# A change to a kernel

A Trainium2 kernel in Tile. Each change is traced through the code before it is run; then its result is given, and at the end why.

## The inputs

From the reference program:

~~~python
D_MODEL = 1024
BATCH = 1
SEQ = 1024
DEPTH = 1
DEC_BATCH = 8
DEC_SEQ = 1
PAST_LEN = 8192
PAGE_SIZE = 128
MIX_WIDTH = 2 * D_MODEL
CONV_CH = MIX_WIDTH // 2
CONV_GROUPS = 16
SHORT_CONV_W = 3
SSM_CH = MIX_WIDTH - CONV_CH
SSM_HEAD_DIM = 64
SSM_HEADS = SSM_CH // SSM_HEAD_DIM
SSM_GROUPS = 2
SSM_STATE = 128
SSM_CONV_W = 4
SSM_CHUNK = 128
XBC_CH = SSM_CH + 2 * SSM_GROUPS * SSM_STATE
IN_COLS = 3 * CONV_CH + SSM_CH + XBC_CH + SSM_HEADS
D_FF = 4 * D_MODEL
ALPHA = (2 * DEPTH) ** 0.25
BETA = (8 * DEPTH) ** -0.25
LN_EPS = 1e-5
RMS_EPS = 1e-5
kernel_name = 'hymba_style_shortconv_mamba2_deepnorm_adaln_step'
_first_inputs = setup_inputs
_narrow_inputs = setup_inputs
~~~

The reference program's inputs, by name, type and shape:

~~~text
x_prompt: float32 [1, 1024, 1024]
x_sample: float32 [8, 1, 1024]
state_conv: float32 [1, 8, 2, 1024]
state_ssm_conv: float32 [1, 8, 3, 1536]
state_ssm: float32 [1, 8, 16, 64, 128]
c_prompt: float32 [1, 1024]
c_sample: float32 [8, 1024]
w_ada: float32 [1, 1024, 6144]
b_ada: float32 [1, 6144]
w_in: float32 [1, 1024, 5648]
conv_w: float32 [1, 3, 1024]
conv_norm_w: float32 [1, 1024]
ssm_conv_w: float32 [1, 4, 1536]
ssm_conv_b: float32 [1, 1536]
dt_bias: float32 [1, 16]
a_log: float32 [1, 16]
d_skip: float32 [1, 16]
ssm_norm_w: float32 [1, 1024]
w_out: float32 [1, 2048, 1024]
ln1_g: float32 [1, 1024]
ln1_b: float32 [1, 1024]
w_up: float32 [1, 1024, 4096]
w_down: float32 [1, 4096, 1024]
ln2_g: float32 [1, 1024]
ln2_b: float32 [1, 1024]
~~~

## The kernel

This version passes the check below. Lines that stand in the diff are not repeated here, as marked.

~~~python
from contextlib import ExitStack
import numpy as np
import concourse.bacc as bacc
import concourse.bass as bass
import concourse.tile as tile
from concourse import mybir
from concourse.bass_utils import run_bass_kernel_spmd
F32 = mybir.dt.float32
F32R = mybir.dt.float32r
AF = mybir.ActivationFunctionType
ALU = mybir.AluOpType
PSUM = bass.MemoryType.PSUM
DRAM = bass.MemoryType.DRAM
P = 128
D = 1024
TP = 1024
NS = 8
T = TP + NS
NB = 3
BW = T // NB
KD = D // P
HEADS = 16
HD = 64
NST = 128
DFF = 4096
EPS = 1e-5
ALPHA = 2.0 ** 0.25
V_CONVW = 0
V_CNORM = V_CONVW + 24
V_SCW = V_CNORM + 8
V_SCB = V_SCW + 48
V_DSK = V_SCB + 12
V_SNORM = V_DSK + 8
V_G1 = V_SNORM + 8
V_B1 = V_G1 + 8
V_G2 = V_B1 + 8
V_B2 = V_G2 + 8
# ... lines 38 to 44 stand in the diff
def blk(ap, lo, hi):
    return ap[:, lo * BW:hi * BW].rearrange("p (b n) -> p b n", n=BW)
def build(tc, ctx, a):
    nc = tc.nc
    dma = nc.sync.dma_start
    act = nc.scalar.activation
    ts = nc.vector.tensor_scalar
    tt = nc.vector.tensor_tensor
    stt = nc.vector.scalar_tensor_tensor
    mm = nc.tensor.matmul
# ... lines 55 to 61 stand in the diff
        uid[0] += 1
        return f"{s}_{uid[0]}"
    def slab(tag, dt=F32):
        return sp.tile([P, T], dt, tag=tag, name=nm(tag), bufs=SLOTS.get(tag, 1))
    def tmp(w=T):
# ... lines 67 to 94 stand in the diff
        stt(y, w, 1.5, y, op0=ALU.add, op1=ALU.mult)
    def vc(base, j):
        return vec[:, base + j:base + j + 1]
    def wsplit(src, w=1024, tags=None):
        def part(tag, dt):
            if tags is None:
                return sp.tile([P, w], dt, tag=tag, name=nm(tag), bufs=2)
            tag = tags["raw whi wlo".split().index(tag)]
            return sp.tile([P, w], dt, tag=tag, name=nm(tag), bufs=SLOTS.get(tag, 1))
        raw = part("raw", F32)
        dma(raw, src)
        hi = part("whi", F32R)
        nc.scalar.copy(hi, raw)
        lo = part("wlo", F32R)
        tt(lo, raw, hi, op=ALU.subtract)
        return hi, lo
    order = [("win", m) for m in [40, 41, 42, 43] + list(range(32, 40))]
    for j in range(8):
        order += [("win", 8 + j), ("win", 16 + j), ("win", j)]
    order += [("win", 24 + j) for j in range(8)]
    order += [("wout", 0, m) for m in range(8)]
    resident = {}
    for b in range(NB):
        for m in range(8):
            if b and m % 2 == 0:
                continue
            order.append(("wout", 1, m) + ((("raw", f"S{m}", f"S{m + 1}"),) if m % 2 == 0 else ()))
    for f in range(NFA):
        order += [("wup", 4 * f + i) for i in range(4)] + [("wda", f, mp) for mp in range(4)]
    spare = [f"U{i}" for i in range(8, 14)] + ["C0", "C1", "C2", "C3", "G", "G"]
    for f in range(NFB):
        order += [("wup", 4 * NFA + 6 * f + i) for i in range(6)]
        for m in range(8):
            tags = ("raw", spare[2 * m - 4], spare[2 * m - 3])
            order.append(("wdb", f, m) + ((tags,) if f == NFB - 1 and m > 1 else ()))
    ahead = []
    def prefetch():
        if order:
            name, *ix = order.pop(0)
            tags = ix.pop() if isinstance(ix[-1], tuple) else None
            src = a[name]
            for i in ix:
                src = src[i]
            ahead.append(((name, *ix), wsplit(src, 768 if name == "wdb" else 1024, tags)))
    def weights(*key):
        if not ahead:
            prefetch()
        got, w = ahead.pop(0)
        assert got == key, (got, key)
        prefetch()
        return w
    def split(src, thi, tlo):
        nc.scalar.copy(thi, src)
        tt(tlo, src, thi, op=ALU.subtract)
    def cols(ap, b):
        return ap[:, b * BW:(b + 1) * BW]
    def term(ps, w, x, i, n, b):
        ko, xh, xl = x
        w_h, w_l = (t[:, ko * P:(ko + 1) * P] for t in w)
        for q, (wt, xt) in enumerate(((w_h, xh), (w_h, xl), (w_l, xh))):
            mm(ps[:, :BW], wt, cols(xt, b), start=(i == 0 and q == 0), stop=(i == n - 1 and q == 2))
    def product(w, ks, evac, blocks=range(NB)):
        for b in blocks:
            ps = psm()
# ... lines 159 to 225 stand in the diff
    sct = const("sct", (P, 8 * NS * 2))
# ... lines 227 to 240 stand in the diff
        nc.gpsimd.memset(t[:, 0:taps - 1], 0.0)
        body = t[:, taps - 1:taps - 1 + T]
        tail = t[:, taps - 1 + T:w].rearrange("p (b k) -> p b k", k=taps)
        return t, w, body, tail
    def convolve(t, w, taps, tail, state, wt, out_p, out_s):
        nc.gpsimd.tensor_copy(tail[:, :, 0:taps - 1], state)
# ... lines 247 to 253 stand in the diff
        nc.gpsimd.tensor_copy(out_s, tail[:, :, 1:taps])
        first = taps - 1 + T
        nc.gpsimd.tensor_copy(r[:, TP:T], r[:, first:first + NS * taps].rearrange("p (b k) -> p b k", k=taps)[:, :, 0]
                              if first + NS * taps <= n else
                              r[:, first:first + (NS - 1) * taps + 1:taps])
        return r
    sst4 = sst.rearrange("p (i b k) -> p i b k", i=12, k=3)
    sct4 = sct.rearrange("p (i b k) -> p i b k", i=8, k=2)
    def xbc(i, dst):
        t, w, body, tail = padded(4)
# ... lines 264 to 288 stand in the diff
    for b in range(NB):
        pd = psm()
        for k in range(KD):
            for q, x in enumerate((uh[k], ul[k])):
                mm(pd[:32, :BW], wds[:, k, :], cols(x, b), start=(k == 0 and q == 0), stop=(k == KD - 1 and q == 1))
# ... lines 294 to 381 stand in the diff
    def hview(ap):
        return ap.rearrange("p (h d) -> p h d", d=HD)
    def ssd_pre(c):
        sl = slice(c * P, (c + 1) * P)
        xg = [sp.tile([P, 2, 512], F32, tag="xg", name=nm("xg"), bufs=2) for _ in range(2)]
        pc = pss()
        for g in range(2):
            mm(pc[:, g * P:(g + 1) * P], bc[g][:, sl], bc[2 + g][:, sl], start=True, stop=True)
        cbm = sp.tile([P, 2, P], F32, tag="cbm", name=nm("cbm"))
        tt(cbm, pc[:, :2 * P].rearrange("p (g s) -> p g s", s=P), tri.unsqueeze(1).to_broadcast([P, 2, P]), op=ALU.mult)
        pb = pss()
        for g in range(2):
            nc.tensor.transpose(pb[:, g * P:(g + 1) * P], bc[g][:, sl], ident)
        bt = sp.tile([P, 2 * P], F32, tag="bt", name=nm("bt"))
        nc.scalar.copy(bt, pb[:, :2 * P])
        Gs = []
        for g in range(2):
            G = sp.tile([P, 8, P], F32, tag="G", name=nm("G"), bufs=2)
            for q in range(2):
# ... lines 401 to 410 stand in the diff
                    mm(o, lowr, dl.rearrange("p h s -> p (h s)"), start=False, stop=True)
                act(G[:, 4 * q:4 * q + 4, :].rearrange("p h s -> p (h s)"), pg, AF.Exp)
            tt(G, G, cbm[:, g].unsqueeze(1).to_broadcast([P, 8, P]), op=ALU.mult)
            px = pss()
            for i in range(4):
                nc.tensor.transpose(px[:, i * P:(i + 1) * P], xs[4 * g + i][:, sl], ident)
            tt(hview(xg[g][:, 0]), hview(px), heads(dt0, c, g), op=ALU.mult)
            tt(hview(xg[g][:, 1]), hview(px), heads(e2, c, g), op=ALU.mult)
            Gs.append(G)
        return xg, bt, Gs
    def ssd_main(c, pre):
        sl = slice(c * P, (c + 1) * P)
        xg, bt, Gs = pre
        yt = sp.tile([P, D], F32, tag="yt", name=nm("yt"))
        for g in range(2):
            gs = slice(g * 512, (g + 1) * 512)
            if c:
                po = pss()
                mm(po, bc[2 + g][:, sl], st[:, gs], start=True, stop=True)
                tt(hview(yt[:, gs]), hview(po), heads(e1, c, g), op=ALU.mult)
            py = pss()
            for h in range(8):
                mm(py[:, h * HD:(h + 1) * HD], Gs[g][:, h, :], xg[g][:, 0, h * HD:(h + 1) * HD], start=True, stop=True)
            if c:
                tt(yt[:, gs], yt[:, gs], py, op=ALU.add)
            else:
                nc.scalar.copy(yt[:, gs], py)
            pst = pss()
            mm(pst, bt[:, g * P:(g + 1) * P], xg[g][:, 1], start=True, stop=True)
            if c:
                tt(hview(st[:, gs]), hview(st[:, gs]), heads(e3, c, g), op=ALU.mult)
# ... lines 442 to 447 stand in the diff
                nc.tensor.transpose(pt[:, i * P:(i + 1) * P], yt[:, g * 512 + i * P:g * 512 + (i + 1) * P], ident)
            for i in range(4):
                x = xs[4 * g + i][:, sl]
                stt(x, x, vc(V_DSK, 4 * g + i), pt[:, i * P:(i + 1) * P], op0=ALU.mult, op1=ALU.add)
    ycd = [dp.tile([P, T], F32, tag=f"ycd{j}", name=f"ycd{j}") for j in range(8)]
    def stat(dst, w, src, n, b0=0, b1=NB):
        for b in range(b0, b1):
            c = slice(b * BW, (b + 1) * BW)
            pn = pss()
            mm(pn[:, :BW], w, src[:, c], start=True, stop=True)
            act(dst[:, c], pn[:, :BW], AF.Identity, bias=eps, scale=1.0 / n)
    def gated(j):
        gc = tmp()
# ... lines 461 to 467 stand in the diff
    def gated_norm(j, y):
        sq = tmp()
# ... lines 470 to 492 stand in the diff
        return [slab(t, F32R) for t in tags]
    kc = []
    def conv_operand(k):
        y = tmp()
        dma(y, ycd[k])
        h, l = pair(early[k] if k < 4 else (f"U{2 * k}", f"U{2 * k + 1}"))
        split(y, h, l)
        kc.append((k, h, l))
    for g in range(2):
        for j in range(4 * g, 4 * g + 4):
            sz = tmp()
            project(24 + j, lambda b, ps: act(cols(sz, b), ps, AF.Silu))
            if 2 <= j < 6:
                conv_operand(j - 2)
            tt(xs[j], xs[j], sz, op=ALU.mult)
            if j % 4 == 0:
                acc = slab("yc")
                act(acc, xs[j], AF.Square)
            else:
                act(sz, xs[j], AF.Square)
                nc.gpsimd.tensor_tensor(acc, acc, sz, op=ALU.add)
        if g:
            for k in range(4, 8):
# ... lines 516 to 526 stand in the diff
        stt(dst[:, lo:hi], ps[:, :hi - lo], mod[:, row + m, 0:1], dst[:, lo:hi], op0=ALU.mult, op1=ALU.add)
        if b == NB - 1:
            gs = sp.tile([P, NS], F32, tag="gs", name=nm("gs"))
            tt(gs, ps[:, hi - lo:], mod[:, row + m, 1:9], op=ALU.mult)
            tt(dst[:, TP:T], dst[:, TP:T], gs, op=ALU.add)
    for m in range(8):
        dma(x1[m], a["xT"][m])
        act(x1[m], x1[m], AF.Copy, scale=ALPHA)
        product(weights("wout", 0, m), kc, lambda b, ps: gate_add(x1[m], ps, M_G1, m, b))
    ks = []
    for k in range(8):
        h, l = pair(("yc", "yc") if k == 0 else early[k - 1] if k < 5 else (f"U{2 * k - 2}", f"U{2 * k - 1}"))
        split(xs[k], h, l)
        ks.append((k, h, l))
    class Norm:
        def __init__(self, x, tags):
            self.x = x
            self.base, self.s, self.q = [slab(t) for t in tags]
        def add(self, m, b0, b1):
# ... lines 546 to 573 stand in the diff
            rsqrt(self.q[:, c], w[:, c], tmp()[:, c])
        def apply(self, m, b0, b1):
            c = slice(b0 * BW, b1 * BW)
            x = self.x[m]
            tt(x[:, c], x[:, c], self.base[:, c], op=ALU.subtract)
            tt(x[:, c], x[:, c], self.q[:, c], op=ALU.mult)
    va = mod[:, M_SC2:M_SC2 + 8, :]
    vb = mod[:, M_SH2:M_SH2 + 8, :]
    vw = tmp(72).rearrange("p (k c) -> p k c", c=9)
    g1b = vec[:, V_G1:V_G1 + 8].unsqueeze(2).to_broadcast([P, 8, 9])
    b1b = vec[:, V_B1:V_B1 + 8].unsqueeze(2).to_broadcast([P, 8, 9])
    tt(vw, va, b1b, op=ALU.mult)
    tt(vb, vb, vw, op=ALU.add)
    tt(va, va, g1b, op=ALU.mult)
    agb = cp.tile([P, 16], F32, tag="agb", name="agb")
    ts(agb, vec[:, V_G1:V_G1 + 16], ALPHA, None, op0=ALU.mult)
    ln1 = Norm(x1, ("st", "U14", "U15"))
    vh = [h for _, h, _ in ks]
    vl = [l for _, _, l in ks]
    def normed(k, b):
        c = slice(b * BW, (b + 1) * BW)
        cpr = slice(b * BW, min((b + 1) * BW, TP))
        ln1.apply(k, b, b + 1)
        v = tmp()
        act(v[:, cpr], x1[k][:, cpr], AF.Identity, scale=va[:, k, 0:1], bias=vb[:, k, 0:1])
        if b == NB - 1:
# ... lines 600 to 605 stand in the diff
        for m in range(8):
            if b == 0 or m % 2:
                wo[m] = weights("wout", 1, m)
            product(wo[m], ks, lambda b, ps: gate_add(x1[m], ps, M_G1, m, b), (b,))
# ... lines 610 to 618 stand in the diff
    def hidden_start(i):
        nonlocal hn
        h, l = pair(ht[hn % len(ht)])
        hn += 1
        r = tmp()
        def evac(b, ps):
            x = cols(r, b)
            act(x, ps, AF.Relu)
            tt(x, x, x, op=ALU.mult)
            split(x, cols(h, b), cols(l, b))
        return weights("wup", i), evac, (h, l)
    def hidden(i):
        w, evac, hl = hidden_start(i)
        product(w, kv, evac)
        return hl
    for f in range(NFA):
        kh = []
        if f == 0:
            two = [hidden_start(i) for i in range(2)]
            for b in range(NB):
                for w, evac, _ in two:
                    product(w, kv, evac, (b,))
            kh = [t[2] for t in two]
        kh += [hidden(4 * f + i) for i in range(len(kh), 4)]
        for mp in range(4):
            w = weights("wda", f, mp)
            for m in (2 * mp, 2 * mp + 1):
                product(w, [(4 * (m % 2) + i, h, l) for i, (h, l) in enumerate(kh)],
                        lambda b, ps: gate_add(x1[m], ps, M_G2, m, b))
    for f in range(NFB):
        kh = [hidden(4 * NFA + 6 * f + i) for i in range(6)]
        kf = [(i, h, l) for i, (h, l) in enumerate(kh)]
        if f < NFB - 1:
            for m in range(8):
                product(weights("wdb", f, m), kf, lambda b, ps: gate_add(x1[m], ps, M_G2, m, b))
            continue
        ln2 = Norm(x1, ("xg", "xg", "yc"))
# ... lines 656 to 662 stand in the diff
            for m in range(8):
                if b == 0:
                    wd.append(weights("wdb", f, m))
                product(wd[m], kf, lambda b, ps: gate_add(x1[m], ps, M_G2, m, b), (b,))
                ln2.add(m, b, b + 1)
                if b:
                    output(m, b - 1)
            ln2.finish(b, b + 1)
        for m in range(8):
            output(m, NB - 1)
_OUT = {
    "o_y": (8, P, T),
    "o_ncp": (P, 8, 2),
    "o_ncs": (P, 8, NS, 2),
    "o_nsp": (P, 12, 3),
    "o_nss": (P, 12, NS, 3),
    "o_st": (P, D),
    "o_ssm": (8, P, NS, NST),
}
def kernel(**inputs):
    g = {k: np.asarray(v) for k, v in inputs.items()}
    c_ = np.ascontiguousarray
    f32 = np.float32
    def cols(v):
        return v.reshape(-1, P).T
    a = {}
    a["xT"] = c_(np.concatenate([g["x_prompt"][0], g["x_sample"][:, 0]], 0).T).reshape(KD, P, T)
    cc = np.concatenate([g["c_prompt"], g["c_sample"]], 0)
    a["cT"] = c_(cc.reshape(9, KD, P).transpose(2, 1, 0)).reshape(P, 72)
    wa = g["w_ada"][0]
    order = []
    for q in range(4):
        order.append(np.concatenate([wa[:, 256 * q:256 * q + 256], wa[:, D + 256 * q:D + 256 * q + 256]], 1))
    for n in range(4, 12):
        order.append(wa[:, 512 * n:512 * n + 512])
    wa = np.stack(order)
    a["wada"] = c_(wa.reshape(12, 4, 2, P, 512).transpose(0, 1, 3, 2, 4)).reshape(12, 4, P, 1024)
    wi = g["w_in"][0]
    a["win"] = c_(wi[:, :44 * P].reshape(KD, P, 44, P).transpose(2, 1, 0, 3)).reshape(44, P, 1024)
    a["wdt"] = c_(wi[:, 44 * P:].reshape(KD, P, 16).transpose(1, 0, 2)).reshape(P, 128)
    a["wout"] = c_(g["w_out"][0].reshape(2, 8, P, 8, P).transpose(0, 3, 2, 1, 4)).reshape(2, 8, P, 1024)
    a["wup"] = c_(g["w_up"][0].reshape(KD, P, 32, P).transpose(2, 1, 0, 3)).reshape(32, P, 1024)
    wd, cut = g["w_down"][0], 4 * NFA * P
    a["wda"] = c_(wd[:cut].reshape(NFA, 4, P, 4, 2, P).transpose(0, 3, 2, 4, 1, 5)).reshape(NFA, 4, P, 1024)
    a["wdb"] = c_(wd[cut:].reshape(NFB, 6, P, 8, P).transpose(0, 3, 2, 1, 4)).reshape(NFB, 8, P, 768)
    a["vec"] = c_(np.concatenate(
        [cols(g["conv_w"][0].reshape(-1)), cols(g["conv_norm_w"][0]), cols(g["ssm_conv_w"][0].reshape(-1)),
         cols(g["ssm_conv_b"][0]), cols(np.repeat(g["d_skip"][0], HD)), cols(g["ssm_norm_w"][0]),
         cols(g["ln1_g"][0]), cols(g["ln1_b"][0]), cols(g["ln2_g"][0]), cols(g["ln2_b"][0]),
         cols(g["b_ada"][0])], 1))
    row = np.concatenate([g["dt_bias"][0], g["a_log"][0]])
    both = np.stack([g["dt_bias"][0], g["a_log"][0]], 1)
    a["dtv"] = c_(np.concatenate([np.broadcast_to(row, (P, 32)), np.tile(both, (8, 1))], 1))
    a["sct"] = c_(g["state_conv"][0].reshape(NS, 2, 8, P).transpose(3, 2, 0, 1)).reshape(P, -1)
    a["sst"] = c_(g["state_ssm_conv"][0].reshape(NS, 3, 12, P).transpose(3, 2, 0, 1)).reshape(P, -1)
    a["ssm"] = c_(g["state_ssm"][0].reshape(NS, 8, P, NST).transpose(1, 2, 0, 3))
    i, j = np.arange(P)[:, None], np.arange(P)[None, :]
    a["tri"] = (i <= j).astype(f32)
    a["low"] = (i > j).astype(f32)
# ... lines 722 to 728 stand in the diff
    for n, s in _OUT.items():
        aps[n] = nc.dram_tensor(n, s, F32, kind="ExternalOutput").ap()
    with tile.TileContext(nc) as tc:
        with ExitStack() as ctx:
            build(tc, ctx, aps)
    r = run_bass_kernel_spmd(nc, [{"in_" + n: v for n, v in a.items()}], core_ids=[0]).results[0]
    y = r["o_y"].reshape(D, T).T
    return (
        c_(y[:TP]).reshape(1, TP, D),
        c_(y[TP:]).reshape(NS, 1, D),
        c_(r["o_ncp"].transpose(2, 1, 0)).reshape(1, 1, 2, D),
        c_(r["o_nsp"].transpose(2, 1, 0)).reshape(1, 1, 3, 12 * P),
        c_(r["o_st"].T).reshape(1, 1, HEADS, HD, NST),
        c_(r["o_ncs"].transpose(2, 3, 1, 0)).reshape(1, NS, 2, D),
        c_(r["o_nss"].transpose(2, 3, 1, 0)).reshape(1, NS, 3, 12 * P),
        c_(r["o_ssm"].transpose(2, 0, 1, 3)).reshape(1, NS, HEADS, HD, NST),
    )
~~~

## The check

Each version is built for the chip and then run in the instruction-level simulator with its race detector on. The run must end, and the outputs must be finite and agree with the reference within bounds. A version can fail by a data race, a semaphore race, a deadlock, NaN or inf, wrong values, a read of memory that it has not written, or a refusal by the build. The simulator fills memory that was never written with NaN and refuses most reads of bytes that still belong to an earlier tile. Tile gives a tile its slot at its first write; tiles of one tag take their slots in the order in which the code first writes them, while other ready work may be reordered; a deadlock over slots is found when the kernel is built.

## Change 1, to the kernel above

~~~diff
--- before.py
+++ after.py
@@ -38,7 +38,7 @@
 V_BADA = V_B2 + 8
 NV = V_BADA + 48
 M_SH1, M_SC1, M_G1, M_SH2, M_SC2, M_G2 = (8 * i for i in range(6))
-MMB = 5
+MMB = 4
 SLOTS = {"raw": 2, "whi": 2, "wlo": 2, "G": 2, "xg": 2, "yc": 2}
 NFB = 2
 NFA = (DFF // P - 6 * NFB) // 4
@@ -55,7 +55,7 @@
     cp = ctx.enter_context(tc.tile_pool(name="cp", bufs=1))
     sp = ctx.enter_context(tc.tile_pool(name="sp", bufs=1))
     pm = ctx.enter_context(tc.tile_pool(name="pm", bufs=MMB, space=PSUM))
-    pq = ctx.enter_context(tc.tile_pool(name="pq", bufs=8 - MMB, space=PSUM))
+    pq = ctx.enter_context(tc.tile_pool(name="pq", bufs=7 - MMB, space=PSUM))
     dp = ctx.enter_context(tc.tile_pool(name="dp", bufs=1, space=DRAM))
     uid = [0]
     def nm(s):
@@ -67,28 +67,36 @@
         return sp.tile([P, w], F32, tag="t", name=nm("t"), bufs=4)
     def psm():
         return pm.tile([P, 512], F32, tag="mm", name=nm("mm"))
+    def psa():
+        return pq.tile([P, 512], F32, tag="ada", name=nm("ada"), bufs=1)
     def pss():
         return pq.tile([P, 512], F32, tag="sm", name=nm("sm"))
     def const(name, shape):
         t = cp.tile(list(shape), F32, tag=name, name=name)
         dma(t, a[name])
         return t
-    cT = const("cT", (P, 72))
+    cT = sp.tile([P, 72], F32, tag="cbm", name="cT")
+    dma(cT, a["cT"])
     vec = const("vec", (P, NV))
-    id9 = const("id9", (18, 9))
+    ident = const("ident", (P, P))
     cs = cp.tile([P, KD, 18], F32R, tag="cs", name="cs")
     cT3 = cT.rearrange("p (k c) -> p k c", c=9)
     nc.scalar.copy(cs[:, :, 0:9], cT3)
     tt(cs[:, :, 9:18], cT3, cs[:, :, 0:9], op=ALU.subtract)
-    bada = cp.tile([P, 48], F32, tag="bada", name="bada")
-    nc.vector.tensor_copy(bada, vec[:, V_BADA:V_BADA + 48])
+    bada = vec[:, V_BADA:V_BADA + 48]
     for t0 in (M_SC1, M_G1, M_SC2, M_G2):
-        lo = t0
-        nc.vector.tensor_scalar_add(bada[:, lo:lo + 8], bada[:, lo:lo + 8], 1.0)
+        nc.vector.tensor_scalar_add(bada[:, t0:t0 + 8], bada[:, t0:t0 + 8], 1.0)
     eps = cp.tile([P, 1], F32, tag="eps", name="eps")
     nc.vector.memset(eps, EPS)
-    def rsqrt(y, v, w):
-        act(y, v, AF.Ln)
+    def after(ins, first):
+        tc.add_manual_dep(ins.ins, first.ins.name, mybir.DependencyInfo(
+            mybir.DependencyClass.NoSync, mybir.DependencyReason.DATA), reason="table")
+    def log_exp_tables():
+        return tc.keep_in_program_order(nc.scalar.preload_act_table_set("natural_log_exp_and_others"))
+    def rsqrt(y, v, w, tables=None):
+        ins = act(y, v, AF.Ln)
+        if tables is not None:
+            after(ins, tables)
         act(y, y, AF.Exp, scale=-0.5)
         act(w, y, AF.Square)
         stt(w, w, -0.5, v, op0=ALU.mult, op1=ALU.mult)
@@ -159,67 +167,68 @@
             for i, x in enumerate(ks):
                 term(ps, w, x, i, len(ks), b)
             evac(b, ps[:, :BW])
+            if not quiet[0]:
+                next(background, None)
     mod = cp.tile([P, 48, 9], F32, tag="mod", name="mod")
-    def ada_part(ps, n, kp, first, last, tags=None):
-        hi, lo = wsplit(a["wada"][n, kp], tags=tags)
-        for k2 in range(2):
-            k = 2 * kp + k2
-            mm(ps[:18, :], cs[:, k, :], hi[:, k2 * 512:(k2 + 1) * 512], start=(first and k2 == 0), stop=False)
-            mm(ps[:18, :], cs[:, k, :], lo[:, k2 * 512:(k2 + 1) * 512], start=False, stop=(last and k2 == 1))
-    def ada_out(sb, rows):
+    def ada_part(ps, k, hi, lo):
+        mm(ps[:18, :], cs[:, k, :], hi, start=(k == 0), stop=False)
+        mm(ps[:18, :], cs[:, k, :], lo, start=False, stop=(k == KD - 1))
+    def ada_out(ps, rows):
+        sb = sp.tile([18, 512], F32, tag="ahi", name=nm("ahi"))
+        nc.scalar.copy(sb, ps[:18, :])
         pt = pss()
         for q in range(4):
-            mm(pt[:, q * 9:(q + 1) * 9], sb[:, q * P:(q + 1) * P], id9, start=True, stop=True)
-        pt3 = pt[:, :36].rearrange("p (q c) -> p q c", c=9)
+            nc.tensor.transpose(pt[:, q * 18:(q + 1) * 18], sb[:, q * P:(q + 1) * P], ident[:18, :18])
+        pt3 = pt[:, :72].rearrange("p (q c) -> p q c", c=18)
         for q0, q1, r in rows:
-            tt(mod[:, r:r + q1 - q0, :], pt3[:, q0:q1, :],
-               bada[:, r:r + q1 - q0].unsqueeze(2).to_broadcast([P, q1 - q0, 9]), op=ALU.add)
+            m = mod[:, r:r + q1 - q0, :]
+            tt(m, pt3[:, q0:q1, 0:9], bada[:, r:r + q1 - q0].unsqueeze(2).to_broadcast([P, q1 - q0, 9]), op=ALU.add)
+            tt(m, m, pt3[:, q0:q1, 9:18], op=ALU.add)
     def ada_later():
         for n in range(4, 12):
-            sb = sp.tile([18, 512], F32, tag="adas", name=nm("adas"))
-            for kp in range(4):
-                ps = pss()
-                ada_part(ps, n, kp, True, True)
-                if kp:
-                    tt(sb, sb, ps[:18, :], op=ALU.add)
-                else:
-                    nc.scalar.copy(sb, ps[:18, :])
-                if kp == 3:
-                    ada_out(sb, ((0, 4, (M_G1, M_SH2, M_SC2, M_G2)[(n - 4) // 2] + 4 * (n % 2)),))
+            ps = psa()
+            for k in range(KD):
+                c = slice((k % 2) * 512, (k % 2 + 1) * 512)
+                hi, lo = wsplit(a["wada"][n, k // 2][:, c], 512, ("raw", "ahi", "alo"))
                 yield
+                ada_part(ps, k, hi, lo)
+            ada_out(ps, ((0, 4, (M_G1, M_SH2, M_SC2, M_G2)[(n - 4) // 2] + 4 * (n % 2)),))
     background = ada_later()
+    quiet = [True]
     uh = [slab(f"U{2 * j}", F32R) for j in range(KD)]
     ul = [slab(f"U{2 * j + 1}", F32R) for j in range(KD)]
     stage = [f"C{i}" for i in range(4)] + ["yc", "yc", "yt", "st"]
     late, ring = [("U12", "U13"), ("U14", "U15")], [("G", "xg")] * 2
-    parts = [("U8", "U9"), ("U10", "U11")] + late + late + ring + late + ring + ring + ring
+    parts = [("U8", "U9"), ("U10", "U11")] + late + late + ring + late + ring + [("S0", "S1"), ("S2", "S3")] + ring
     xin = []
     for q in range(4):
         for j in (2 * q, 2 * q + 1):
             x = slab(f"S{j}")
             dma(x, a["xT"][j])
             xin.append(x)
-        ps = pss()
+        ps = psa()
         for kp in range(4):
             i = 4 * q + kp
-            ada_part(ps, q, kp, kp == 0, kp == 3, (stage[i % 8], *parts[i]))
+            hi, lo = wsplit(a["wada"][q, kp], tags=(stage[i % 8], *parts[i]))
+            for k2 in range(2):
+                c = slice(k2 * 512, (k2 + 1) * 512)
+                ada_part(ps, 2 * kp + k2, hi[:, c], lo[:, c])
         if q < 2:
             prefetch()
-        sb = sp.tile([18, 512], F32, tag="adas", name=nm("adas"))
-        nc.scalar.copy(sb, ps[:18, :])
-        ada_out(sb, ((0, 2, M_SH1 + 2 * q), (2, 4, M_SC1 + 2 * q)))
+        ada_out(ps, ((0, 2, M_SH1 + 2 * q), (2, 4, M_SC1 + 2 * q)))
         for j in (2 * q, 2 * q + 1):
             x, s, b = xin[j], mod[:, M_SC1 + j], mod[:, M_SH1 + j]
+            (nc.gpsimd.tensor_scalar if j % 2 else ts)(
+                x[:, :TP], x[:, :TP], s[:, 0:1], b[:, 0:1], op0=ALU.mult, op1=ALU.add)
             nc.gpsimd.tensor_tensor(x[:, TP:], x[:, TP:], s[:, 1:9], op=ALU.mult)
             nc.gpsimd.tensor_tensor(x[:, TP:], x[:, TP:], b[:, 1:9], op=ALU.add)
-            ts(x[:, :TP], x[:, :TP], s[:, 0:1], b[:, 0:1], op0=ALU.mult, op1=ALU.add)
             split(x, uh[j], ul[j])
     wdt = sp.tile([P, KD * 16], F32, tag="cbm", name="wdt")
     dma(wdt, a["wdt"])
     tri = const("tri", (P, P))
-    low = const("low", (P, P))
+    low = tmp(P)
+    dma(low, a["low"])
     ones = const("ones", (P, P))
-    ident = const("ident", (P, P))
     half = const("half", (P, P))
     id16 = const("id16", (32, 16))
     dtv = const("dtv", (P, 34))
@@ -227,14 +236,15 @@
     sst = const("sst", (P, 12 * NS * 3))
     lowr = cp.tile([P, P], F32R, tag="lowr", name="lowr")
     nc.vector.tensor_copy(lowr, low)
+    low = lowr.bitcast(F32)
     ku = [(k, uh[k], ul[k]) for k in range(KD)]
+    todo = []
     def project(m, evac):
         product(weights("win", m), ku, evac)
-        next(background, None)
+        if todo:
+            todo.pop(0)()
     ncp = cp.tile([P, 8, 2], F32, tag="ncp", name="ncp")
-    ncs = cp.tile([P, 8, NS, 2], F32, tag="ncs", name="ncs")
     nsp = cp.tile([P, 12, 3], F32, tag="nsp", name="nsp")
-    nss = cp.tile([P, 12, NS, 3], F32, tag="nss", name="nss")
     def padded(taps):
         w = taps - 1 + T + NS * taps
         t = tmp(w)
@@ -247,7 +257,7 @@
         nc.gpsimd.tensor_copy(tail[:, :, taps - 1], t[:, taps - 1 + TP:taps - 1 + T])
         n = w - taps + 1
         r = tmp(n)
-        ts(r, t[:, 0:n], wt(0), None, op0=ALU.mult)
+        act(r, t[:, 0:n], AF.Copy, scale=wt(0))
         for k in range(1, taps):
             stt(r, t[:, k:k + n], wt(k), r, op0=ALU.mult, op1=ALU.add)
         nc.gpsimd.tensor_copy(out_p, t[:, TP:TP + taps - 1])
@@ -264,25 +274,25 @@
         project(32 + i, lambda b, ps: nc.scalar.copy(cols(body, b), ps))
         xbc_conv(i, dst, t, w, tail)
     def xbc_conv(i, dst, t, w, tail):
-        r = convolve(t, w, 4, tail, sst4[:, i], lambda k: vc(V_SCW + 12 * k, i), nsp[:, i], nss[:, i])
+        r = convolve(t, w, 4, tail, sst4[:, i], lambda k: vc(V_SCW + 12 * k, i), nsp[:, i], sst4[:, i])
         act(dst, r[:, :T], AF.Silu, bias=vc(V_SCB, i))
     bc = [slab(f"C{i}") for i in range(4)]
     xs = [slab(f"S{j}") for j in range(8)]
     pair0 = [(padded(4), weights("win", 40 + i)) for i in range(2)]
-    banks = [(i, b, psm()) for i, b in ((0, 0), (0, 1), (0, 2), (1, 0), (1, 1))]
+    banks = [(i, b, psm() if i == 0 or b == 0 else pss()) for i, b in ((0, 0), (0, 1), (0, 2), (1, 0), (1, 1), (1, 2))]
     for k in range(KD):
         for i, b, ps in banks:
             term(ps, pair0[i][1], ku[k], k, KD, b)
     for i, b, ps in banks:
         nc.scalar.copy(cols(pair0[i][0][2], b), ps[:, :BW])
-    product(pair0[1][1], ku, lambda b, ps: nc.scalar.copy(cols(pair0[1][0][2], b), ps), range(2, 3))
+    quiet[0] = False
     for i in range(2):
         t, w, body, tail = pair0[i][0]
         xbc_conv(8 + i, bc[i], t, w, tail)
     for i in range(2, 4):
         xbc(8 + i, bc[i])
     wdt3 = wdt.rearrange("p (k h) -> p k h", h=16)
-    wds = sp.tile([P, KD, 32], F32R, tag="dh", name="wds")
+    wds = sp.tile([P, KD, 32], F32R, tag="dh", name="wds", bufs=2)
     nc.scalar.copy(wds[:, :, 0:16], wdt3)
     tt(wds[:, :, 16:32], wdt3, wds[:, :, 0:16], op=ALU.subtract)
     dts = tmp()
@@ -294,88 +304,99 @@
         nc.scalar.copy(cols(dts[:32], b), pd[:32, :BW])
     NC = TP // P
     DW = NC * HEADS + NS
-    pt = pss()
-    for c in range(NC):
-        mm(pt[:, c * 16:(c + 1) * 16], dts[:32, c * P:(c + 1) * P], id16, start=True, stop=True)
-    mm(pt[:16, 128:136], id16, dts[:32, TP:T], start=True, stop=True)
+    def dt_rows(dst, src, bias):
+        tt(dst, src[0], bias, op=ALU.add)
+        tt(dst, dst, src[1], op=ALU.add)
     def small(tag, w=DW, dt=F32, p=P):
         return cp.tile([p, w], dt, tag=tag, name=tag)
-    dt0, dt1, dt2, dt3 = small("dt0"), tmp(DW), tmp(DW), tmp(DW)
+    dt0 = small("dt0")
     nc.vector.memset(dt0, 0.0)
-    tt(dt0[:, :128].rearrange("p (c h) -> p c h", h=16), pt[:, :128].rearrange("p (c h) -> p c h", h=16),
-       dtv[:, 0:16].unsqueeze(1).to_broadcast([P, NC, 16]), op=ALU.add)
-    tt(dt0[:16, 128:136], pt[:16, 128:136], dtv[:16, 32:33].to_broadcast([16, NS]), op=ALU.add)
-    stt(dt1, dt0, -1.0, dt0, op0=ALU.mult, op1=ALU.max)
-    act(dt1, dt1, AF.Exp, scale=-1.0)
-    ea = cp.tile([P, 34], F32, tag="ea", name="ea")
-    act(ea, dtv, AF.Exp)
-    ts(dt2, dt1, 2.0, None, op0=ALU.add)
-    nc.vector.reciprocal(dt2, dt2)
-    tt(dt1, dt1, dt2, op=ALU.mult)
-    tt(dt2, dt1, dt1, op=ALU.mult)
-    nterm = 9
-    ts(dt3, dt2, 1.0 / (2 * nterm + 1), 1.0 / (2 * nterm - 1), op0=ALU.mult, op1=ALU.add)
-    for n in range(nterm - 2, -1, -1):
-        tt(dt3, dt3, dt2, op=ALU.mult)
-        ts(dt3, dt3, 1.0 / (2 * n + 1), None, op0=ALU.add)
-    tt(dt3, dt3, dt1, op=ALU.mult)
-    ts(dt0, dt0, 0.0, None, op0=ALU.max)
-    stt(dt0, dt3, 2.0, dt0, op0=ALU.mult, op1=ALU.add)
     dta = small("dta")
-    stt(dta[:, :128].rearrange("p (c h) -> p c h", h=16), dt0[:, :128].rearrange("p (c h) -> p c h", h=16), -1.0,
-        ea[:, 16:32].unsqueeze(1).to_broadcast([P, NC, 16]), op0=ALU.mult, op1=ALU.mult)
     dds = cp.tile([16, 2 * NS], F32, tag="dds", name="dds")
-    nc.vector.tensor_copy(dds[:, 0:NS], dt0[:16, 128:136])
-    stt(dds[:, NS:], dt0[:16, 128:136], -1.0, ea[:16, 33:34].to_broadcast([16, NS]), op0=ALU.mult, op1=ALU.mult)
-    act(dds[:, NS:], dds[:, NS:], AF.Exp)
     dah = small("dah", 128, F32R)
     dal = small("dal", 128, F32R)
-    split(dta[:, :128], dah, dal)
     e1, e2, e3 = small("e1", 128), small("e2", 128), small("e3", 128)
-    for dst, w in ((e1, tri), (e2, low), (e3, ones)):
-        pe = pss()
-        mm(pe[:, :128], w, dta[:, :128], start=True, stop=True)
-        act(dst, pe[:, :128], AF.Exp)
-    tt(e2, e2, dt0[:, :128], op=ALU.mult)
-    pt = pss()
-    for i in range(4):
-        nc.tensor.transpose(pt[:NS, i * P:(i + 1) * P], bc[i][:, TP:T], ident)
-    bcs = tmp(512)[:NS]
-    nc.scalar.copy(bcs, pt[:NS, :])
+    ddx = cp.tile([P, 8, 16], F32, tag="ddx", name="ddx")
     bcd = dp.tile([NS, 512], F32, tag="bcd", name="bcd")
-    dma(bcd, bcs)
-    pdd = pss()
-    sel = tmp()
-    nc.vector.tensor_copy(sel[:16, :D].rearrange("p (h d) -> p h d", d=HD),
-                          id16[:16, :].unsqueeze(2).to_broadcast([16, HEADS, HD]))
-    for j in range(8):
-        mm(pdd[:, j * 16:(j + 1) * 16], sel[:16, j * P:(j + 1) * P], dds, start=True, stop=True)
-    ddx = cp.tile([P, 8, 16], F32, tag="ddx", name="ddx")
-    nc.scalar.copy(ddx, pdd[:, :128].rearrange("p (j c) -> p j c", c=16))
-    def sample_step(g):
-        bb = sp.tile([P, NS, P], F32, tag="G", name=nm("G"), bufs=2)
-        cb = sp.tile([P, NS, P], F32, tag="G", name=nm("G"), bufs=2)
-        dma(bb, bcd[:, g * P:(g + 1) * P].partition_broadcast(P))
-        dma(cb, bcd[:, (2 + g) * P:(3 + g) * P].partition_broadcast(P))
-        for j in range(4 * g, 4 * g + 4):
-            s0 = sp.tile([P, NS, NST], F32, tag="xg", name=nm("xg"), bufs=2)
-            w0 = sp.tile([P, NS, NST], F32, tag="xg", name=nm("xg"), bufs=2)
-            dma(s0, a["ssm"][j])
-            xdt = sp.tile([P, NS], F32, tag="xdt", name=nm("xdt"))
-            x = xs[j][:, TP:T]
-            tt(xdt, x, ddx[:, j, 0:NS], op=ALU.mult)
-            tt(s0, s0, ddx[:, j, NS:].unsqueeze(2).to_broadcast([P, NS, NST]), op=ALU.mult)
-            nc.gpsimd.tensor_tensor(w0, bb, xdt.unsqueeze(2).to_broadcast([P, NS, NST]), op=ALU.mult)
-            tt(s0, s0, w0, op=ALU.add)
-            dma(a["o_ssm"][j], s0)
-            nc.gpsimd.tensor_tensor(w0, s0, cb, op=ALU.mult)
-            ys = sp.tile([P, NS], F32, tag="ys", name=nm("ys"))
-            nc.vector.tensor_reduce(ys, w0, axis=mybir.AxisListType.X, op=ALU.add)
-            stt(x, x, vc(V_DSK, j), ys, op0=ALU.mult, op1=ALU.add)
+    def dt_start():
+        pt = pss()
+        for c in range(NC):
+            nc.tensor.transpose(pt[:, c * 32:(c + 1) * 32], dts[:32, c * P:(c + 1) * P], ident[:32, :32])
+        p4 = pt[:, :256].rearrange("p (c q h) -> p c q h", q=2, h=16)
+        dt_rows(dt0[:, :128].rearrange("p (c h) -> p c h", h=16), (p4[:, :, 0], p4[:, :, 1]),
+                dtv[:, 0:16].unsqueeze(1).to_broadcast([P, NC, 16]))
+        mm(pt[:16, 256:264], id16, dts[:32, TP:T], start=True, stop=True)
+        tt(dt0[:16, 128:136], pt[:16, 256:264], dtv[:16, 32:33].to_broadcast([16, NS]), op=ALU.add)
+        softplus()
+        act(dtv, dtv, AF.Exp)
+        stt(dta[:, :128].rearrange("p (c h) -> p c h", h=16), dt0[:, :128].rearrange("p (c h) -> p c h", h=16), -1.0,
+            dtv[:, 16:32].unsqueeze(1).to_broadcast([P, NC, 16]), op0=ALU.mult, op1=ALU.mult)
+        nc.vector.tensor_copy(dds[:, 0:NS], dt0[:16, 128:136])
+        stt(dds[:, NS:], dt0[:16, 128:136], -1.0, dtv[:16, 33:34].to_broadcast([16, NS]), op0=ALU.mult, op1=ALU.mult)
+        act(dds[:, NS:], dds[:, NS:], AF.Exp)
+        split(dta[:, :128], dah, dal)
+    def dt_sums():
+        for dst, w in ((e1, tri), (e2, low), (e3, ones)):
+            pe = pss()
+            mm(pe[:, :128], w, dta[:, :128], start=True, stop=True)
+            act(dst, pe[:, :128], AF.Exp)
+        tt(e2, e2, dt0[:, :128], op=ALU.mult)
+    def sample_rows():
+        pt = pss()
+        for i in range(4):
+            nc.tensor.transpose(pt[:NS, i * P:(i + 1) * P], bc[i][:, TP:T], ident)
+        bcs = tmp(512)[:NS]
+        nc.scalar.copy(bcs, pt[:NS, :])
+        dma(bcd, bcs)
+        pdd = pss()
+        sel = tmp()
+        nc.vector.tensor_copy(sel[:16, :D].rearrange("p (h d) -> p h d", d=HD),
+                              id16[:16, :].unsqueeze(2).to_broadcast([16, HEADS, HD]))
+        for j in range(8):
+            mm(pdd[:, j * 16:(j + 1) * 16], sel[:16, j * P:(j + 1) * P], dds, start=True, stop=True)
+        nc.scalar.copy(ddx, pdd[:, :128].rearrange("p (j c) -> p j c", c=16))
+    def softplus():
+        dt1, dt2, dt3 = tmp(DW), tmp(DW), tmp(DW)
+        stt(dt1, dt0, -1.0, dt0, op0=ALU.mult, op1=ALU.max)
+        act(dt1, dt1, AF.Exp, scale=-1.0)
+        ts(dt2, dt1, 2.0, None, op0=ALU.add)
+        nc.vector.reciprocal(dt2, dt2)
+        tt(dt1, dt1, dt2, op=ALU.mult)
+        tt(dt2, dt1, dt1, op=ALU.mult)
+        nterm = 9
+        ts(dt3, dt2, 1.0 / (2 * nterm + 1), 1.0 / (2 * nterm - 1), op0=ALU.mult, op1=ALU.add)
+        for n in range(nterm - 2, -1, -1):
+            tt(dt3, dt3, dt2, op=ALU.mult)
+            ts(dt3, dt3, 1.0 / (2 * n + 1), None, op0=ALU.add)
+        tt(dt3, dt3, dt1, op=ALU.mult)
+        ts(dt0, dt0, 0.0, None, op0=ALU.max)
+        stt(dt0, dt3, 2.0, dt0, op0=ALU.mult, op1=ALU.add)
+    wide = {}
+    def sample_step(j):
+        g = j // 4
+        if j % 4 == 0:
+            for i, nme in ((g, "b"), (2 + g, "c")):
+                wide[nme] = sp.tile([P, NS, P], F32, tag="G", name=nm("G"), bufs=2)
+                dma(wide[nme], bcd[:, i * P:(i + 1) * P].partition_broadcast(P))
+        s0, w0 = (sp.tile([P, NS, NST], F32, tag="xg", name=nm("xg"), bufs=2) for _ in range(2))
+        dma(s0, a["ssm"][j])
+        xdt = sp.tile([P, NS], F32, tag="xdt", name=nm("xdt"))
+        x = xs[j][:, TP:T]
+        ptt = nc.gpsimd.tensor_tensor
+        ptt(s0, s0, ddx[:, j, NS:].unsqueeze(2).to_broadcast([P, NS, NST]), op=ALU.mult)
+        ptt(xdt, x, ddx[:, j, 0:NS], op=ALU.mult)
+        ptt(w0, wide["b"], xdt.unsqueeze(2).to_broadcast([P, NS, NST]), op=ALU.mult)
+        tt(s0, s0, w0, op=ALU.add)
+        dma(a["o_ssm"][j], s0)
+        ptt(w0, s0, wide["c"], op=ALU.mult)
+        ys = sp.tile([P, NS], F32, tag="ys", name=nm("ys"))
+        nc.vector.tensor_reduce(ys, w0, axis=mybir.AxisListType.X, op=ALU.add)
+        stt(x, x, vc(V_DSK, j), ys, op0=ALU.mult, op1=ALU.add)
+    dt_start()
+    todo += [lambda: None, dt_sums, sample_rows]
+    todo += [lambda: None] + [lambda j=j: sample_step(j) for j in range(8)]
     for i in range(8):
         xbc(i, xs[i])
-        if i == 3:
-            sample_step(0)
     st = sp.tile([P, D], F32, tag="st", name="st")
     def heads(ap, c, g):
         return ap[:, c * 16 + 8 * g:c * 16 + 8 * g + 8].unsqueeze(2).to_broadcast([P, 8, HD])
@@ -401,10 +422,10 @@
                 pg = pss()
                 for r in range(2):
                     h0 = c * 16 + 8 * g + 4 * q + 2 * r
-                    dh = sp.tile([P, 2, P], F32R, tag="dh", name=nm("dh"))
-                    dl = sp.tile([P, 2, P], F32R, tag="dl", name=nm("dl"))
+                    dh = sp.tile([P, 2, P], F32R, tag="dh", name=nm("dh"), bufs=2)
+                    dl = sp.tile([P, 2, P], F32R, tag="dl", name=nm("dl"), bufs=2)
                     for d, src in ((dh, dah), (dl, dal)):
-                        tt(d, tri.unsqueeze(1).to_broadcast([P, 2, P]),
+                        nc.gpsimd.tensor_tensor(d, tri.unsqueeze(1).to_broadcast([P, 2, P]),
                            src[:, h0:h0 + 2].unsqueeze(2).to_broadcast([P, 2, P]), op=ALU.mult)
                     o = pg[:, r * 256:(r + 1) * 256]
                     mm(o, lowr, dh.rearrange("p h s -> p (h s)"), start=True, stop=False)
@@ -442,6 +463,9 @@
                 tt(st[:, gs], st[:, gs], pst, op=ALU.add)
             else:
                 nc.scalar.copy(st[:, gs], pst)
+        return yt
+    def ssd_end(c, yt):
+        sl = slice(c * P, (c + 1) * P)
         for g in range(2):
             pt = pss()
             for i in range(4):
@@ -461,7 +485,7 @@
         project(8 + j, lambda b, ps: nc.scalar.copy(cols(gc, b), ps))
         t, w, body, tail = padded(3)
         project(16 + j, lambda b, ps: tt(cols(body, b), ps, cols(gc, b), op=ALU.mult))
-        r = convolve(t, w, 3, tail, sct4[:, j], lambda k: vc(V_CONVW + 8 * k, j), ncp[:, j], ncs[:, j])
+        r = convolve(t, w, 3, tail, sct4[:, j], lambda k: vc(V_CONVW + 8 * k, j), ncp[:, j], sct4[:, j])
         y = slab("yc")
         project(j, lambda b, ps: tt(cols(y, b), ps, cols(r, b), op=ALU.mult))
         return y
@@ -470,23 +494,25 @@
         act(sq, y, AF.Square)
         stat(sq, half, sq, HD)
         rs = tmp()
-        rsqrt(rs, sq, tmp())
+        rsqrt(rs, sq, tmp(), tables)
         stt(y, y, vc(V_CNORM, j), rs, op0=ALU.mult, op1=ALU.mult)
         dma(ycd[j], y)
+    tables = log_exp_tables()
     y = gated(0)
-    sample_step(1)
     pre = ssd_pre(0)
     for c in range(NC):
-        ssd_main(c, pre)
+        yt = ssd_main(c, pre)
         if c + 1 < NC:
             pre = ssd_pre(c + 1)
+        ssd_end(c, yt)
+        if c + 1 < NC:
             y1 = gated(c + 1)
         gated_norm(c, y)
         y = y1
     dma(a["o_nsp"], nsp)
-    dma(a["o_nss"], nss)
+    dma(a["o_nss"], sst4)
     dma(a["o_ncp"], ncp)
-    dma(a["o_ncs"], ncs)
+    dma(a["o_ncs"], sct4)
     dma(a["o_st"], st)
     early = [("C0", "C1"), ("C2", "C3"), ("G", "G"), ("xg", "xg")]
     def pair(tags):
@@ -516,11 +542,12 @@
                 conv_operand(k)
         stat(acc, ones, acc, 512)
         rs = tmp()
-        rsqrt(rs, acc, tmp())
+        rsqrt(rs, acc, tmp(), log_exp_tables())
         for j in range(4 * g, 4 * g + 4):
             stt(xs[j], xs[j], vc(V_SNORM, j), rs, op0=ALU.mult, op1=ALU.mult)
     for _ in background:
         pass
+    quiet[0] = True
     x1 = [slab(f"U{m}") for m in range(8)]
     def gate_add(dst, ps, row, m, b):
         lo, hi = b * BW, min((b + 1) * BW, TP)
@@ -546,28 +573,32 @@
             c = slice(b0 * BW, b1 * BW)
             x = self.x[m]
             if m == 0:
-                self.total(self.base, x, P, b0, b1)
+                self.total(self.base, (x,), P, b0, b1)
             tt(x[:, c], x[:, c], self.base[:, c], op=ALU.subtract)
             if m == 0:
                 act(self.q[:, c], x[:, c], AF.Square)
-            else:
-                w = tmp()
-                act(w[:, c], x[:, c], AF.Square)
-                nc.gpsimd.tensor_tensor(self.q[:, c], self.q[:, c], w[:, c], op=ALU.add)
-                if m == 1:
-                    tt(self.s[:, c], self.x[0][:, c], x[:, c], op=ALU.add)
-                else:
-                    tt(self.s[:, c], self.s[:, c], x[:, c], op=ALU.add)
-        def total(self, dst, src, n, b0, b1):
+                return
+            w = tmp()
+            act(w[:, c], x[:, c], AF.Square)
+            if m == 7:
+                self.last = w
+                return
+            nc.gpsimd.tensor_tensor(self.q[:, c], self.q[:, c], w[:, c], op=ALU.add)
+            tt(self.s[:, c], (self.s if m > 1 else self.x[0])[:, c], x[:, c], op=ALU.add)
+        def total(self, dst, srcs, n, b0, b1, bias=None):
             for b in range(b0, b1):
                 c = slice(b * BW, (b + 1) * BW)
                 pn = pss()
-                mm(pn[:, :BW], ones, src[:, c], start=True, stop=True)
-                act(dst[:, c], pn[:, :BW], AF.Copy, scale=1.0 / n)
+                for i, src in enumerate(srcs):
+                    mm(pn[:, :BW], ones, src[:, c], start=(i == 0), stop=(i == len(srcs) - 1))
+                if bias is None:
+                    act(dst[:, c], pn[:, :BW], AF.Copy, scale=1.0 / n)
+                else:
+                    act(dst[:, c], pn[:, :BW], AF.Identity, scale=1.0 / n, bias=bias)
         def finish(self, b0, b1):
             c = slice(b0 * BW, b1 * BW)
-            self.total(self.base, self.s, D, b0, b1)
-            stat(self.q, ones, self.q, D, b0, b1)
+            self.total(self.base, (self.s, self.x[7]), D, b0, b1)
+            self.total(self.q, (self.q, self.last), D, b0, b1, eps)
             w = self.s
             act(w[:, c], self.base[:, c], AF.Square)
             tt(w[:, c], self.q[:, c], w[:, c], op=ALU.subtract)
@@ -600,6 +631,8 @@
             tt(v[:, TP:], x1[k][:, TP:], va[:, k, 1:9], op=ALU.mult)
             tt(v[:, TP:], v[:, TP:], vb[:, k, 1:9], op=ALU.add)
         split(v[:, c], vh[k][:, c], vl[k][:, c])
+    def rescale(k, b):
+        c = slice(b * BW, (b + 1) * BW)
         act(x1[k][:, c], x1[k][:, c], AF.Identity, scale=agb[:, k:k + 1], bias=agb[:, 8 + k:9 + k])
     wo = {}
     for b in range(NB):
@@ -610,9 +643,12 @@
             ln1.add(m, b, b + 1)
             if b:
                 normed(m, b - 1)
+                rescale(m, b - 1)
         ln1.finish(b, b + 1)
     for k in range(8):
         normed(k, NB - 1)
+    for k in range(8):
+        rescale(k, NB - 1)
     kv = [(k, vh[k], vl[k]) for k in range(8)]
     ht = [("S0", "S1"), ("S2", "S3"), ("S4", "S5"), ("S6", "S7"), ("U14", "U15"), ("yt", "st")]
     hn = 0
@@ -656,7 +692,10 @@
         def output(m, b):
             c = slice(b * BW, (b + 1) * BW)
             ln2.apply(m, b, b + 1)
-            act(x1[m][:, c], x1[m][:, c], AF.Identity, scale=vc(V_G2, m), bias=vc(V_B2, m))
+            if b == NB - 1 and m % 2:
+                ts(x1[m][:, c], x1[m][:, c], vc(V_G2, m), vc(V_B2, m), op0=ALU.mult, op1=ALU.add)
+            else:
+                act(x1[m][:, c], x1[m][:, c], AF.Identity, scale=vc(V_G2, m), bias=vc(V_B2, m))
             dma(a["o_y"][m, :, c], x1[m][:, c])
         wd = []
         for b in range(NB):
@@ -722,7 +761,6 @@
     a["ones"] = np.ones((P, P), f32)
     a["ident"] = np.eye(P, dtype=f32)
     a["half"] = (i // HD == j // HD).astype(f32)
-    a["id9"] = np.tile(np.eye(9, dtype=f32), (2, 1))
     a["id16"] = np.tile(np.eye(16, dtype=f32), (2, 1))
     nc = bacc.Bacc("TRN2", target_bir_lowering=False, num_devices=1)
     aps = {n: nc.dram_tensor("in_" + n, v.shape, F32, kind="ExternalInput").ap() for n, v in a.items()}
~~~

### Trace

1. Diff, in order.
- `MMB` 5→4, `pq` bufs 3, new `psa` tag "ada" bufs 1: PSUM banks.
- `cT` moves to tag "cbm"; `id9` goes, `ident` loads early; `bada` becomes a view of `vec`.
- `after`, `log_exp_tables`, `rsqrt(..., tables)`: order of activation tables.
- `product` advances `background` per block unless `quiet`.
- `ada_part`, `ada_out`, `ada_later`: tags "ahi", "alo"; transposes; 18 columns summed on VectorE.
- Prologue `parts` use S0..S3; `low` moves to `tmp`, then a bitcast of `lowr`.
- `project` pops `todo`; `ncs`/`nss` replaced by `sct4`/`sst4`.
- `convolve` starts on ScalarE; `banks` has six tiles.
- dt block becomes functions; `sample_step(j)` runs one head block per `todo` entry, tags "G", "xg".
- `dh`/`dl` bufs 2, built on GpSimd; `ssd_end` split from `ssd_main`.
- `Norm` sums two sources in PSUM; `rescale` is split off; `output` alternates engines.

2. PSUM count. `pm` 4 + "sm" 3 + "ada" 1 = 8 banks of 2 KiB, exactly what the Trainium skill's PSUM page gives per partition. `banks` takes `psm` for (0,0),(0,1),(0,2),(1,0) = 4 and `pss` for (1,1),(1,2) = 2 of 3. It fits.

3. Prologue tags. At q=3, i=12 and 13 take S0,S1 and S2,S3. The tiles `xin[0..3]` on them were last read by `split(x, uh[j], ul[j])` in trips q=0 and q=1, earlier in the code. U12..U15 serve as parts for i=2..5, 8, 9, all before `uh[6]`, `ul[6]`, `uh[7]`, `ul[7]` are written at q=3. No tile is required later than its successor.

4. `ada_out`: does the sum over hi and lo survive without `id9`? `pt` holds 4×18 = 72 columns; the first `tt` adds columns 0:9 to `bada`, the second adds 9:18. Each has one PSUM input. `ident` is loaded before, and `ident[:18, :18]` matches the 18 rows of `sb`. Values hold.

5. `ada_later`, slot "ahi" (1 slot): trip k writes `hi`, yields, then `ada_part` reads it before trip k+1 writes. After k=7 `sb` takes the slot and the transposes read it before the next n. The group in "ada" spans many products, but no other tile lies in that bank, so its `start` clears nothing else's bits. Remaining work is drained by `for _ in background` before `gate_add` reads `mod`.

6. `low = lowr.bitcast(F32)`: `lowr` is written by `tensor_copy(lowr, low)` from the loaded temporary; zeros and ones are unchanged. `dt_sums` reads the rebound name. In-place `sst4[:, i]`: `convolve` first copies `state` to `tail`, then writes `out_s`; both are on GpSimd, and Tile orders the accesses to the same tile.

7. `dt_start`: `dts` plus `dt1..dt3` makes four "t" tiles, equal to 4 slots. `dts` is read by the transposes and by the `mm` with `id16`, which come before `softplus`. Each 32-column transpose supplies two 16-column halves and `dt_rows` adds both. Those values close.

8. `todo`: which project runs which entry? The list has `lambda: None, dt_sums, sample_rows` (3), `lambda: None` (1), and `sample_step(0..7)` (8): 12 entries. It is filled after the calls `xbc(8 + i, bc[i])`, whose projects found it empty. Projects after that:
- `xbc(0)`: no-op; `xbc(1)`: `dt_sums`; `xbc(2)`: `sample_rows`; `xbc(3)`: no-op.
- `xbc(4)`: step 0; `xbc(5)`: step 1; `xbc(6)`: step 2; `xbc(7)`: step 3.
- `gated(0)` has three projects, 8+j, 16+j and j: steps 4, 5, 6.

Eleven entries are gone. Data order is sound so far: step 0 reads `xs[0]` written in `xbc(0)`, step 3 reads `xs[3]` from `xbc(3)`.

9. Where does step 7 run? After `y = gated(0)` come `pre = ssd_pre(0)`, then for c=0 `ssd_main(0, pre)`, `ssd_pre(1)`, `ssd_end(0, yt)`, and only then `gated(1)`, whose first project pops `sample_step(7)`. So step 7 is traced after two `ssd_pre` calls and one `ssd_main`.

10. Does it hold a slot across those? `if j % 4 == 0` makes `wide["b"]` and `wide["c"]` at j=4, each on tag "G" with bufs=2. They fill both slots. Step 7 reads them: `ptt(w0, wide["b"], ...)` and `ptt(w0, s0, wide["c"], ...)`. Neither can be released before step 7's reads complete.

`ssd_pre(0)` allocates `G = sp.tile([P, 8, P], F32, tag="G", ..., bufs=2)` for g=0, first written by `act(G[:, 4 * q:...], pg, AF.Exp)`. That write needs a "G" slot, hence step 7.

11. Step 7 must write `s0` and `w0` on tag "xg", 2 slots. In code order the "xg" tiles after step 6 are the two of `ssd_pre(0)`, then the two of `ssd_pre(1)`, then step 7's pair. First writes of one tag keep that order. The pair of `ssd_pre(0)` is read in `ssd_main(0)` by `mm(py..., Gs[g][:, h, :], xg[g][:, 0, ...])`, which needs `Gs`. So:
- G of chunk 0 waits for `wide` to be released, i.e. step 7;
- step 7's `s0` waits for "xg" slots, i.e. `ssd_main(0)` (and chunk 1's pair as well);
- `ssd_main(0)` waits for G of chunk 0.

The cycle has no way out on any order. In the version before, `sample_step(1)` ran whole before `ssd_pre(0)`; that ordering has been removed.

12. Is the count affected by a hidden line? The three `project` lines of `gated` and the project line of `xbc` are all printed. One no-op fewer, or one more project before `ssd_pre(0)`, would change it; the printed text shows neither.

13. Remaining places, briefly. `dh`/`dl` on GpSimd touch SBUF only, which the Trainium skill's PSUM page requires of that engine. `Norm.finish` reads `self.last`, set at m=7 in the same block b, before `finish`. `total` adds `self.x[7]` and `self.last` to sums that omit m=7, and passes `eps` as bias. `rescale` follows `normed` for the same (k, b), so `v` is taken before x1 changes. `keep_in_program_order` and `preload_act_table_set` are builder calls whose behaviour the printed lines do not show.

14. Weighing. The only certain fault found is the cycle over tags "G" and "xg" in chunk 0's preparation. It comes from 12 `todo` entries against 11 projects and holds on every schedule. The forecast is that the build will find a deadlock over slots; a refusal by an unseen builder check is the lesser alternative.

Verdict before the run: it deadlocks (chance of passing: 4 in 100).

### Result

The version deadlocked.

~~~text
DeadlockException: Deadlock detected!
Tile U0_1093_6620 (needed by I-6628, InstDMACopy from kernel.py::560) is waiting for a slot of tag 'U0' of pool 'sp' (bufs=1); all of that tag's slots are held by U0_1_85.
Tile U1_1094_6621 (needed by I-6717, InstDMACopy from kernel.py::560) is waiting for a slot of tag 'U1' of pool 'sp' (bufs=1); all of that tag's slots are held by U1_9_93.
Tile U2_1095_6622 (needed by I-6806, InstDMACopy from kernel.py::560) is waiting for a slot of tag 'U2' of pool 'sp' (bufs=1); all of that tag's slots are held by U2_2_86.
Tile U3_1096_6623 (needed by I-6895, InstDMACopy from kernel.py::560) is waiting for a slot of tag 'U3' of pool 'sp' (bufs=1); all of that tag's slots are held by U3_10_94.
Tile U4_1097_6624 (needed by I-6984, InstDMACopy from kernel.py::560) is waiting for a slot of tag 'U4' of pool 'sp' (bufs=1); all of that tag's slots are held by U4_3_87.
Tile U5_1098_6625 (needed by I-7073, InstDMACopy from kernel.py::560) is waiting for a slot of tag 'U5' of pool 'sp' (bufs=1); all of that tag's slots are held by U5_11_95.
Tile U6_1099_6626 (needed by I-7162, InstDMACopy from kernel.py::560) is waiting for a slot of tag 'U6' of pool 'sp' (bufs=1); all of that tag's slots are held by U6_4_88.
Tile U7_1100_6627 (needed by I-7251, InstDMACopy from kernel.py::560) is waiting for a slot of tag 'U7' of pool 'sp' (bufs=1); all of that tag's slots are held by U7_12_96.
Tile G_405_2460 (needed by I-2474, InstActivation from kernel.py::433) is waiting for a slot of tag 'G' of pool 'sp' (bufs=2); all of that tag's slots are held by G_352_2177, G_353_2179.
Tile sm_423_2512 (needed by I-2517, InstMatmult from kernel.py::431) is waiting for a slot of tag 'sm' of pool 'pq' (bufs=3); all of that tag's slots are held by sm_406_2461, sm_411_2475, sm_418_2498.
Tile dh_442_2575 (needed by I-2577, InstTensorTensor from kernel.py::428) is waiting for a slot of tag 'dh' of pool 'sp' (bufs=2); all of that tag's slots are held by dh_424_2513, dh_426_2519.
[cut]
~~~

## Trying a fix

Steps 8 to 11 found it. `G_405_2460`, needed by the activation I-2474, is a first write in `ssd_pre(0)`; the holders `G_352_2177` and `G_353_2179` are `wide["b"]` and `wide["c"]`, opened at j=4. `sample_step(7)` must run before `ssd_pre(0)`. The message is cut.

~~~diff
--- before.py
+++ after.py
@@ -500,4 +500,6 @@
     tables = log_exp_tables()
     y = gated(0)
+    while todo:
+        todo.pop(0)()
     pre = ssd_pre(0)
     for c in range(NC):
~~~

The loop empties `todo` before `ssd_pre(0)`. Step 7's two "xg" tiles then follow step 6's, and its reads free both "G" slots before chunk 0 asks for them. The entry takes no "t" and no PSUM tile, so no count grows. The `dh`, `sm` and U0 to U7 waits look like consequences. The risk left is a second fault in the later phases, which the build had not scheduled, or a wrong value that only the run can show. Chance of passing: 85 in 100.

The patched version passed the check.

The run confirms that the added loop, which empties `todo` before `ssd_pre(0)`, cures the fault, and that no second fault stood behind it for this check; the patched version was not run on a chip. All other entries stay where they were. Given up is only the place of `sample_step(7)` between the products of `gated(1)`. Dropping one `lambda: None` would also do by count, though no run tested that.

## Why change 1 failed

The rule comes from the check's statement of Tile: tiles of one tag are first written in the order of the code. Other ready work may be reordered, but step 7's "xg" pair cannot pass the pairs of the two `ssd_pre` calls. Before the change, `sample_step(1)` stood whole between `y = gated(0)` and `pre = ssd_pre(0)`, so the last reads of its "G" tiles came before chunk 0 asked for that tag.

On a chip. The build stops while the instructions are being ordered, so no program exists and nothing reaches a chip.

The trace in hindsight. The forecast was right; steps 8 to 11 decided it. Step 12's remark on one no-op fewer is true by count, eleven entries against eleven projects, and the patched version likewise puts `sample_step(7)` before `ssd_pre(0)`, but without touching the list. It keeps the PSUM split, the "ahi" and "alo" streaming, the in-place `sst4` and `sct4`, and the calls `keep_in_program_order` and `preload_act_table_set` that step 13 left open, so those doubts are settled for the build and the simulator only.

To carry over. When work is queued and popped once per call, count the entries against the calls before the next user of the same tags, and see whether an entry left over still reads a tile that holds a slot which that user needs. It is a deadlock when that entry cannot be moved ahead, as here, where its own first writes on another tag come after those of tiles whose release waits for that user.
